# A change to a kernel

A Trainium2 kernel in raw Bass. Each change is traced through the code before it is run; then its result is given, and at the end why.

## The inputs

From the reference program:

~~~python
D_MODEL = 1024
BATCH = 1
SEQ = 512
DEPTH = 1
HEAD_DIM = 64
A_GROUPS = ((128, 1), (512, 4), (2048, 16))
A_HEADS = 4
B_Q_HEADS = 8
B_KV_HEADS = 2
B_GROUP = B_Q_HEADS // B_KV_HEADS
B_WINDOW = 128
C_HEADS = 4
X_HEADS = 4
MEM_LEN = 256
D_FF = -(-8 * D_MODEL // (3 * 256)) * 256
NUM_BUCKETS = 32
MAX_DISTANCE = 2048
BLOCK = 128
N_A_BIAS = len(A_GROUPS) * A_HEADS
N_BIAS_HEADS = N_A_BIAS + B_Q_HEADS
FGATE_BIAS = 3.0
NEG_INF = -1e30
LN_EPS = 1e-5
ALPHA = (2 * DEPTH) ** 0.25
BETA = (8 * DEPTH) ** -0.25
IN_SPLITS = (
    len(A_GROUPS) * A_HEADS * HEAD_DIM,
    len(A_GROUPS) * A_HEADS * HEAD_DIM,
    len(A_GROUPS) * A_HEADS * HEAD_DIM,
    B_Q_HEADS * HEAD_DIM,
    B_KV_HEADS * HEAD_DIM,
    B_KV_HEADS * HEAD_DIM,
    C_HEADS * HEAD_DIM,
    C_HEADS * HEAD_DIM,
    C_HEADS * HEAD_DIM,
    C_HEADS,
    3 * D_MODEL,
)
IN_WIDTH = sum(IN_SPLITS)
SPLIT_POINTS = [int(p) for p in np.cumsum(IN_SPLITS)[:-1]]
~~~

The reference program's inputs, by name, type and shape:

~~~text
x: float32 [1, 512, 1024]
mem: float32 [1, 256, 1024]
w_in: float32 [1, 1024, 6916]
b_in: float32 [1, 6916]
attn_sinks: float32 [1, 8]
w_branch_a: float32 [1, 256, 1024]
w_branch_b: float32 [1, 512, 1024]
w_branch_c: float32 [1, 256, 1024]
w_mix_out: float32 [1, 1024, 1024]
ln1_g: float32 [1, 1024]
ln1_b: float32 [1, 1024]
w_xq: float32 [1, 1024, 256]
w_xkv: float32 [1, 1024, 512]
w_xo: float32 [1, 256, 1024]
ln2_g: float32 [1, 1024]
ln2_b: float32 [1, 1024]
w_ffn_in: float32 [1, 1024, 5632]
w_ffn_out: float32 [1, 2816, 1024]
ln3_g: float32 [1, 1024]
ln3_b: float32 [1, 1024]
rel_bias: float32 [32, 20]
~~~

## The kernel

This version passes the check below. Parts that the changes do not touch are left out, as marked.

~~~python
from contextlib import ExitStack
import numpy as np
import concourse.bass as bass
from concourse import mybir
from concourse.alu_op_type import AluOpType as ALU
F32 = mybir.dt.float32
F32R = mybir.dt.float32r
BF16 = mybir.dt.bfloat16
ACT = mybir.ActivationFunctionType
P = 128
D = 1024
SEQ = 512
# ... lines 13 to 18 left out
D_FF = 2816
N_BIAS = N_G * N_AH + N_BH
N_BUCKETS, MAX_DIST = 32, 2048
ALPHA = 2.0 ** 0.25
LN_EPS = 1e-5
SCALE = DH ** -0.5
MASK = -1e30
HUGE = 3e38
QA, KA, VA0 = 0, 768, 1536
QB, KB, VB0 = 2304, 2816, 2944
QC, KC, VC0 = 3072, 3328, 3584
GATES = 3844
IN_W = GATES + 3 * D
VBC_N = 128 + 256 + 4
# ... lines 33 to 39 stand in the diff
PAD_LINE = 488
HOLD_SMALL = 320
N_TAB_A = 3 * (P // ROW_COPIES)
N_TAB_ALL = N_TAB_A + P // ROW_COPIES
def t5_bucket(dist):
    exact = N_BUCKETS // 2
    safe = np.maximum(dist, exact).astype(np.float32)
    large = exact + (np.log(safe / exact) / np.log(MAX_DIST / exact) * (N_BUCKETS - exact)).astype(np.int32)
    return np.where(dist < exact, dist, np.minimum(large, N_BUCKETS - 1)).astype(np.int32)
def table_constants():
    d1 = 2 * P - 1 - np.arange(SEG1)
    d4 = P - 1 - np.arange(SEG4)
    dist = np.concatenate([d1, 4 * d4, 4 * d4])
    bucket = t5_bucket(np.maximum(dist, 0))
# ... lines 54 to 65 left out
PV0 = 4
PQA = 6
PVBC = 18
# ... lines 69 to 78 left out
N_PAIR = D // 256
# ... lines 80 to 93 left out
def products_in_order():
    order = []
    for n in range(N_BLOCK):
        order.append(("P1", n))
        if n:
            order.append(("P4", n - 1))
        order.append(("P5", n))
        if n:
            order.append(("P3", n - 1))
        order += [("P6", n), ("P2", n), ("P7", n)]
    return order + [("P4", N_BLOCK - 1), ("P3", N_BLOCK - 1)]
PRODUCT = {key: m for m, key in enumerate(products_in_order())}
LAST = N_BLOCK - 1
N_FIRST = 8
N_DEEP = 4
T_FIRST = FF_T - N_TAIL
OUT_PRODUCTS = ["P1", "P5", "P6", "P2", "P7", "P3", "P4"]
BANK_ORDER = [0, 2, 4, 6, 5, 7, 1, 3]
# ... lines 112 to 118 stand in the diff
            order.append(("P4", n - 1))
        order.append(("P5", n))
# ... lines 121 to 127 stand in the diff
            order.append(("P1", n))
            if inner:
                order.append(("P4", n - 1))
            order.append(("P5", n))
            if inner:
                order.append(("P3", n - 1))
            order += [("P6", n), ("P2", n), ("P7", n)]
        n = 3 * i - 1
        order += [("K0", 2 * i), ("K4", 2 * i), ("P4", n), ("P3", n), ("K0", 2 * i + 1), ("K4", 2 * i + 1)]
    return order
GATE_OP = {key: m for m, key in enumerate(gate_products_in_order())}
N_GATE_OPS = len(GATE_OP)
N_GATE_BLOCK = 3 * (N_PAIR - 1)
GATE_HALVES = (N_HEAD_BLOCK // 2 + (N_GATE_BLOCK + 1) // 2, N_HEAD_BLOCK // 2 + N_GATE_BLOCK // 2)
# ... lines 142 to 172 left out
        for at, kind, b0, first in ((1, "A1", 896, True), (3, "A2", 1408, False)):
# ... lines 174 to 211 left out
def front_for_splitters():
    order, split = [], PVBC
    for i, (what, n) in enumerate(FRONT):
        nxt = n if what == "piece" else min(m for w, m in FRONT[i:] if w == "piece")
        if what != "back" and nxt + 1 > split:
            split = nxt + 1
            order.append(("split", split))
        order.append((what, n))
    return order
# ... lines 221 to 223 left out
        first = 2 * j - 7 if j < 8 else C_SCORES_AT[j - 8]
# ... lines 225 to 227 left out
def build_layer(nc, A, out):
    JOBS = make_jobs() + make_cross_jobs()
# ... lines 230 to 252 left out
    for n, (j, g) in enumerate(group_list):
        kind, h, first, last = JOBS[j][1][g][2:]
# ... lines 255 to 260 left out
        if last:
# ... lines 262 to 283 left out
    with ExitStack() as ctx:
# ... lines 285 to 461 left out
        ps = ctx.enter_context(nc.psum_tensor("ps", [P, 8, 512], F32))
# ... lines 463 to 472 left out
        seg_ps, seg_ready, seg_out, table_in = sem("seg_ps"), sem("seg_ready"), sem("seg_out"), sem("table_in")
# ... lines 474 to 516 left out
        g_hi, g_lo, g_prod = sem("g_hi"), sem("g_lo"), sem("g_prod")
        g_seed, g_u2, g_u3, g_c22, g_c12 = sem("g_seed"), sem("g_u2"), sem("g_u3"), sem("g_c22"), sem("g_c12")
# ... lines 519 to 591 left out
        def left_operand(kind, part):
# ... lines 593 to 595 left out
            if kind == "P2":
# ... lines 597 to 604 left out
        def right_operand(kind, n):
            if kind == "P1":
                return w_quarter(n, 0, 0)
            if kind == "P2":
# ... lines 609 to 646 left out
        def gate_left(kind, n, part):
# ... lines 648 to 650 left out
            if kind == "P2":
# ... lines 652 to 666 left out
        def gate_right(kind, n):
# ... lines 668 to 674 left out
            return gate_quarter(n, *{"P1": (0, 0), "P2": (1, 0), "P3": (1, 1), "P7": (0, 1)}[kind])
        def block_no(n):
            return n + N_HEAD_BLOCK
        def loads_before(n):
            return (n + N_HEAD_BLOCK) // 2 + 1
# ... lines 680 to 697 left out
        def h_left(kind, part):
# ... lines 699 to 702 left out
            if kind == "P2":
# ... lines 704 to 713 left out
        def out_right(kind, k):
            if kind in ("P5", "P6", "P4"):
                return out_t(0 if kind == "P5" else 1, k)
            row, col = {"P1": (0, 0), "P2": (1, 0), "P3": (1, 1), "P7": (0, 1)}[kind]
# ... lines 718 to 720 left out
        OUT_BANKS = {"P1": (0, 2), "P2": (0, 2), "P5": (5, 7), "P3": (1, 3), "P6": (4, 6), "P7": (4, 6), "P4": (4, 6)}
        def pieces_counted(p):
            return PVBC - PQA + 1 if p == PVBC else 1
# ... lines 724 to 745 left out
        def raw_piece(p):
# ... lines 747 to 751 left out
            if PVBC <= p < PQB:
# ... lines 753 to 758 left out
        def is_tile_piece(p):
            return PQA <= p < PVBC or PQB <= p < PM or PKX <= p < PVX or PF <= p < PO
# ... lines 761 to 768 left out
        def chunk_loads(c):
# ... lines 770 to 772 left out
            if p < PV0:
# ... lines 774 to 777 left out
            if p < PVBC:
# ... lines 779 to 806 left out
        for c in range(CO + FF_PAIR):
            if CO + N_FIRST // 2 <= c < CO + T_FIRST // 2:
                continue
            if PQA // 2 <= c < PVBC // 2:
# ... lines 811 to 817 left out
        def _(sp):
# ... lines 819 to 827 left out
            def load(c):
                if PVBC // 2 <= c < PVBC // 2 + 2:
                    sp.wait_ge(g_lo, GATE_OP["P3", c - PVBC // 2 - 2] + 1)
# ... lines 831 to 847 left out
            def tables(tab, rows, h0, nh, width, cols):
                for a in range(0, P, ROW_COPIES):
                    src = bass.AP(rows, h0 * ROW_COPIES * width + P - 1 - a,
                                  [[width - 1, ROW_COPIES], [ROW_COPIES * width, nh], [1, cols]])
                    sp.dma_start(tab[a:a + ROW_COPIES, h0:h0 + nh, :], src).then_inc(table_in, 16)
            def head_weights(c):
                n = c - PVBC // 2
                if n < 2 - N_HEAD_BLOCK:
                    sp.wait_ge(lo_done, last_piece(c - 2) + 1)
                else:
                    sp.wait_ge(g_lo, GATE_OP["P3", n - 2] + 1)
                k8 = raw[c % 2][:, :].rearrange("p (k c) -> p k c", k=KT)
                n0 = 256 * block_no(n)
                sp.dma_start(k8[:, 0:4, :], w_in[:, 0:4, n0:n0 + 256]).then_inc(gate_half[c % 2], 16)
                sp.dma_start(k8[:, 4:8, :], w_in[:, 4:8, n0:n0 + 256]).then_inc(gate_in[c % 2], 16)
            for c in range(2, CG):
                if PQA // 2 <= c < PVBC // 2:
                    head_weights(c)
                else:
                    load(c)
                if c == TAB_A_AFTER:
# ... lines 869 to 874 stand in the diff
                    tables(tab1, rows1, N_AH, N_BH, SEG1, 256)
                if c == 3:
                    sp.dma_start(memt_raw[:, :, :], A["memt"].rearrange("(k p) m -> p k m", p=P)).then_inc(mem_in, 16)
            for q in range(4):
                sp.wait_ge(lo_done, PG + 2 * q - 2)
                k8 = raw[q % 2][:, :].rearrange("p (k c) -> p k c", k=KT)
                if q < 3:
                    n0 = GATES + q * D
                    sp.dma_start(k8, w_in[:, :, n0:n0 + 256]).then_inc(raw_in[q % 2], 16)
                else:
                    for w, (k0, k1) in zip(w_br, ((0, 2), (2, 6), (6, 8))):
                        sp.dma_start(k8[:, k0:k1, :], w[:, :, 0:256]).then_inc(raw_in[1], 16)
            def branch_weights(i):
                if i > 1:
                    sp.wait_ge(g_lo, GATE_OP["K4", 2 * i - 1] + 1)
                for w, (k0, k1) in zip(w_br, ((0, 2), (2, 6), (6, 8))):
                    sp.dma_start(branch_w[:, k0:k1, :], w[:, :, i * 256:(i + 1) * 256]).then_inc(branch_in, 16)
            for i in range(1, N_PAIR):
                for n in range(3 * i - 3, 3 * i):
# ... lines 894 to 897 left out
                    else:
                        if n % 3 == 2:
                            branch_weights(i)
                        sp.wait_ge(g_lo, GATE_OP["P3", n - 2] + 1)
# ... lines 902 to 906 left out
            sp.wait_ge(g_lo, GATE_OP["P3", N_GATE_BLOCK - 2] + 1)
            load(CM + 1)
            sp.wait_ge(g_lo, GATE_OP["P3", N_GATE_BLOCK - 1] + 1)
            load(CM)
            sp.wait_ge(g_prod, GATE_OP["P6", N_GATE_BLOCK - 1] + 1)
# ... lines 912 to 972 left out
        def _(pool):
# ... lines 974 to 1009 left out
            def gate_weight_sums(n):
                pool.wait_ge(gate_half[raw_of(n)], 16 * loads_before(n))
                if n > -N_HEAD_BLOCK:
                    pool.wait_ge(g_t2_done, block_no(n))
                    pool.wait_ge(g_lo, GATE_OP["P5", n - 1] + 1)
                pool.tensor_tensor(g_t1[:, :, :], gate_quarter(n, 0, 1), gate_quarter(n, 0, 0), ALU.subtract).then_inc(g_t1_done, 1)
            pool.wait_ge(rel_ready, 3)
            gate_weight_sums(-N_HEAD_BLOCK)
# ... lines 1018 to 1023 left out
            for n in range(1 - N_HEAD_BLOCK, 0):
# ... lines 1025 to 1082 left out
        def _(act):
            def split(p):
                c = chunk_of(p)
                act.wait_ge(raw_in[c % 2], arrive_at[c])
                if p == PO:
                    act.wait_ge(prod_done, PRODUCT["P5", LAST] + 1)
                elif PO < p < PO + 3:
                    act.wait_ge(prod_done, PRODUCT["P7", LAST] + 1 if p == PO + 1 else len(PRODUCT))
                elif p == PO + T_FIRST:
                    act.wait_ge(out_prod, out_op("P6", N_DEEP))
                elif p == PO + T_FIRST + 1:
                    act.wait_ge(right_lo, out_op("P5", N_DEEP))
                elif p == PO + T_FIRST + 2:
                    act.wait_ge(piece_done, counted(PO + N_FIRST - 1) + 1)
                elif p == PO + T_FIRST + 3:
                    act.wait_ge(right_lo, out_op("P1", N_DEEP))
# ... lines 1099 to 1105 stand in the diff
                act.copy(hi, src).then_inc(hi_done, pieces_counted(p))
            def turn_drain(n, count):
                t, hf = n // 2, n % 2
                act.wait_ge(turned, count + 1 - KT)
                act.copy(xt_hi[:, 4 * hf:4 * hf + 4, t * P:(t + 1) * P],
                         ps[:, 2 * t + hf, :].rearrange("p (k c) -> p k c", k=4)).then_inc(turn_hi, 1)
            def first_split(k):
                act.wait_ge(first_in[k] if k < 3 else raw_in[0], 16)
                cols = slice(512 * (k % 2), 512 * (k % 2) + 512)
                act.copy(w_hi[1 - k // 2][:, cols], raw[0][:, 512 * k:512 * k + 512]).then_inc((first_hi, hi_done)[k % 2], 1)
            def x_split(k):
                act.wait_ge(x_in[k if k < 4 else k // 2 + 2], 16)
                act.copy(xt_hi[:, k, :], xt_raw[:, k, :]).then_inc(turn_hi, 1)
# ... lines 1119 to 1170 left out
            def gate_round(kind, n):
                m = GATE_OP[kind, n]
                if kind in ("K0", "K4"):
                    act.wait_ge(branch_in, 48 * (n // 2))
                elif kind == "P1":
                    act.wait_ge(gate_half[raw_of(n)], 16 * loads_before(n))
                elif kind in ("P2", "P3"):
                    act.wait_ge(gate_in[raw_of(n)], 16 * loads_before(n))
                else:
                    act.wait_ge({"P5": g_t1_done, "P6": g_t2_done, "P7": g_t3_done, "P4": g_t4_done}[kind], block_no(n) + 1)
                first = m - GATE_OP["P1", 0] if n >= 0 else m
                if first >= 4 or first < 0:
                    act.wait_ge(g_prod, m - 3)
                elif n < 0:
                    act.wait_ge(piece_done, PQA - 1 if first < 2 else PQA)
                else:
                    act.wait_ge(piece_done, PG + 7 if first < 2 else PG + 8)
                act.copy(gate_slot(n, m, 0), gate_right(kind, n)).then_inc(g_hi, 1)
            def gate_seed(n):
                act.wait_ge(g_prod, GATE_OP["P1", n] + 1)
                if n >= 0 and n % 3 == 0:
                    act.wait_ge(merged_even, n // 3 + 1)
                elif n == 1:
                    act.wait_ge(merged_odd, 1)
                act.copy(gate_c(n), gate_a(n)).then_inc(g_seed, 1)
            def gate_u2(n):
                act.wait_ge(g_prod, GATE_OP["P6", n] + 1)
                if 2 - N_HEAD_BLOCK <= n < 0:
                    act.wait_ge(proj_out, PQA + 2 * (block_no(n) - 1))
                act.copy(gate_held(n)[:, LO], gate_c(n)).then_inc(g_u2, 1)
            def gate_u3(n):
                act.wait_ge(g_prod, GATE_OP["P7", n] + 1)
                act.copy(gate_held(n)[:, HI], gate_c(n)).then_inc(g_u3, 1)
            def head_left(n):
                act.wait_ge(g_prod, GATE_OP["P2", n] + 1)
                head_out(n, LO, gate_a(n))
            def head_right(n):
                act.wait_ge(g_prod, GATE_OP["P4", n] + 1)
                head_out(n, HI, gate_c(n))
            def head_out(n, cols, src):
                p = 2 * block_no(n)
                dst = qk[:, p, cols]
                if p % 6 >= 2:
                    rows = slice(cols.start // 4, cols.stop // 4)
                    dst = qk[:, p, :].rearrange("p (s i) -> p s i", s=4)[:, :, rows]
                    src = src.rearrange("p (i s) -> p s i", s=4)
                if p < T_KA:
                    act.activation(dst, src, ACT.Identity, bias=bias_q[:, p:p + 1], scale=SCALE).then_inc(sig_left, 1)
                else:
                    act.activation(dst, src, ACT.Identity, bias=bias_t[:, p:p + 1]).then_inc(sig_left, 1)
# ... lines 1221 to 1228 stand in the diff
                        gate_round("P6", n)
                        head_right(n - 1)
                    gate_round("P2", n)
                    if first:
# ... lines 1233 to 1243 stand in the diff
                        if first:
# ... lines 1245 to 1261 stand in the diff
                        split(n)
                elif what == "scores":
                    for b in range(len(JOBS[n][0])):
                        exps(n, b)
                        if (n, b) == (N_AH - 1, 1):
                            split(AMID_SCORES)
                elif what == "piece":
                    if n == 22:
                        act.wait_ge(abs_ready, 1)
                        act.activation(fl[:, 1, :, :], fl[:, 0, :, :], ACT.Exp).then_inc(act_f, 1)
                        act.wait_ge(act_f, 1)
                        act.activation(fl[:, 2, :, :], fl[:, 1, :, :], ACT.Ln, bias=1.0).then_inc(act_f, 1)
                elif what == "turns":
# ... lines 1275 to 1308 left out
            def sigmoid_left(n):
                i, br = n // 3 + 1, n % 3
                act.wait_ge(g_prod, GATE_OP["P2", n] + 1)
                act.wait_ge(merged_even, i)
                sigmoid(sg[:, 2 * br, LO], gate_a(n), i, br, 0).then_inc(sig_left, 1)
            def sigmoid_right(n):
                i, br = n // 3 + 1, n % 3
                act.wait_ge(g_prod, GATE_OP["P4", n] + 1)
# ... lines 1317 to 1326 left out
            def gate_first(n):
                gate_round("P2", n)
                gate_seed(n)
                gate_round("P7", n)
                gate_u2(n)
                gate_round("P1", n + 1)
                gate_round("P4", n)
                sigmoid_left(n)
                gate_round("P5", n + 1)
                gate_u3(n)
                merged_round(2 * (n // 3) + 1)
            def gate_inner(n, last):
                i = n // 3 + 1
                gate_round("P3", n - 1)
                gate_seed(n)
                gate_round("P6", n)
                sigmoid_right(n - 1)
                gate_round("P2", n)
                gate_round("P7", n)
                gate_u2(n)
                if last:
                    gate_round("K0", 2 * i)
                    gate_round("K4", 2 * i)
                else:
                    gate_round("P1", n + 1)
                gate_round("P4", n)
                sigmoid_second(n - 1)
                sigmoid_left(n)
                if not last:
                    gate_round("P5", n + 1)
                    gate_u3(n)
            def gate_tail(i):
                n = 3 * i - 1
                gate_u3(n)
                gate_round("P3", n)
                gate_round("K0", 2 * i + 1)
                gate_round("K4", 2 * i + 1)
                sigmoid_right(n)
                if i < N_PAIR - 1:
                    gate_round("P1", n + 1)
                    gate_round("P5", n + 1)
                sigmoid_second(n)
                merged_round(2 * i)
                if i < N_PAIR - 1:
                    gate_round("P6", n + 1)
                else:
                    act.wait_ge(g_prod, GATE_OP["K0", 2 * i + 1] + 1)
# ... lines 1374 to 1387 left out
            gate_round("P1", 0)
            gate_round("P5", 0)
            merged_round(0)
            gate_round("P6", 0)
# ... lines 1392 to 1396 left out
            act.wait_ge(g_prod, N_GATE_OPS)
# ... lines 1398 to 1474 left out
            def op_round(kind, n):
# ... lines 1476 to 1480 left out
                elif kind in ("P2", "P3"):
# ... lines 1482 to 1504 left out
            def silu_left(n):
                act.wait_ge(prod_done, PRODUCT["P2", n] + 1)
# ... lines 1507 to 1525 left out
            def ffn_block(n):
# ... lines 1527 to 1538 left out
                op_round("P2", n)
# ... lines 1540 to 1585 left out
            def out_round(kind, k):
                m = out_op(kind, k)
                if kind in ("P1", "P2", "P3"):
                    act.wait_ge(wide_in[{"P1": (0, 0), "P2": (1, 0), "P3": (1, 1)}[kind]], 16 if kind == "P2" else 32)
# ... lines 1590 to 1624 left out
        def _(dve):
# ... lines 1626 to 1632 left out
            def rest_of(p):
                dve.wait_ge(hi_done, counted(p) + 1)
                src, hi, lo = raw_piece(p)
                dve.tensor_tensor(lo, src, f32(hi), ALU.subtract).then_inc(lo_done, pieces_counted(p))
# ... lines 1637 to 1658 left out
            def drain_piece(p):
                if p == PV0 + 1:
                    dve.wait_ge(piece_done, p + 1)
                    for b in range(2):
                        dve.tensor_tensor(va[:, 2 * b:2 * b + 2, 0:256], ps[:, b, :].rearrange("p (t c) -> p t c", t=2),
                                          bv[:, 0:256].unsqueeze(1).broadcast_to([P, 2, 256]), ALU.add).then_inc(proj_out, 1)
                elif p == PV12 + 3:
                    dve.wait_ge(piece_done, p + 1)
                    for t in range(TT):
                        dve.tensor_tensor(va[:, t, 256:768], ps[:, 2 + t, :], bv[:, 256:768], ALU.add).then_inc(proj_out, 1)
                elif p == PVBC + 3:
                    dve.wait_ge(piece_done, p + 1)
                    for t in (3, 0, 1, 2):
                        dve.tensor_tensor(vbc[:, t, :], ps[:, 4 + t, 0:VBC_N], bv[:, 768:768 + VBC_N], ALU.add).then_inc(proj_out, 1)
                    dve.wait_ge(proj_out, 18 + 4)
                    dve.scalar_tensor_tensor(out=fl[:, 0, :, :], in0=vbc[:, :, 384:388], scalar=-1.0,
                                             in1=vbc[:, :, 384:388], op0=ALU.mult, op1=ALU.min).then_inc(abs_ready, 1)
                elif PQB <= p < PG:
                    n = p - PQB
                    dve.wait_ge(piece_done, p + 1)
                    bank = 4 + (n + 3) % 4
                    if n == 4:
                        dve.wait_ge(score_ps, bank_index[(N_AH - 1, 3)] + 1)
                        for kv in range(2):
                            for hf in range(2):
                                ins = dve.tensor_scalar(qk[64 * hf:64 * hf + 64, T_KB + kv, :], ps[64 * kv:64 * kv + 64, bank, :],
                                                        bias_t[64 * kv:64 * kv + 64, 22:23], None, ALU.add)
                        ins.then_inc(proj_out, 1)
                    elif n < 7:
                        tile, col = (T_QB + n, 18 + n) if n < 4 else (T_QC + n - 5, 24 + n - 5)
                        dve.tensor_scalar(qk[:, tile, :], ps[:, bank, :], bias_t[:, col:col + 1], SCALE,
                                          ALU.add, ALU.mult).then_inc(proj_out, 1)
                    else:
                        dve.tensor_scalar(qk[:, T_KC + n - 7, :], ps[:, bank, :], bias_t[:, 26 + n - 7:27 + n - 7], None,
                                          ALU.add).then_inc(proj_out, 1)
# ... lines 1694 to 1770 left out
            rest_of(2)
            x_rest(6)
            x_rest(7)
            rest_of(3)
            def gate_op_rest(kind, n):
                m = GATE_OP[kind, n]
                dve.wait_ge(g_hi, m + 1)
                dve.tensor_tensor(gate_slot(n, m, 1), gate_right(kind, n), f32(gate_slot(n, m, 0)), ALU.subtract).then_inc(g_lo, 1)
            def gate_t23(n):
                dve.wait_ge(g_t1_done, block_no(n) + 1)
                dve.wait_ge(gate_in[raw_of(n)], 16 * loads_before(n))
                if n not in (0, -N_HEAD_BLOCK):
                    dve.wait_ge(g_lo, GATE_OP["P4", n - 1] + 1)
                dve.tensor_tensor(second_sum(n), gate_quarter(n, 1, 1), g_t1[:, :, :], ALU.subtract).then_inc(g_t2_done, 1)
                dve.tensor_tensor(gate_quarter(n, 0, 1), gate_quarter(n, 1, 1), gate_quarter(n, 0, 1),
                                  ALU.subtract).then_inc(g_t3_done, 1)
            def gate_t4(n):
                dve.wait_ge(g_lo, GATE_OP["P6", n] + 1)
                dve.tensor_tensor(second_sum(n), gate_quarter(n, 1, 0), second_sum(n), ALU.subtract).then_inc(g_t4_done, 1)
            def gate_c22(n):
                dve.wait_ge(g_u3, block_no(n) + 1)
                dve.tensor_tensor(gate_held(n)[:, HI], gate_b(n), gate_held(n)[:, HI], ALU.add).then_inc(g_c22, 1)
            def gate_c12(n):
                dve.wait_ge(g_prod, GATE_OP["P3", n] + 1)
                dve.wait_ge(g_u2, block_no(n) + 1)
                dve.tensor_tensor(gate_held(n)[:, LO], gate_b(n), gate_held(n)[:, LO], ALU.add).then_inc(g_c12, 1)
            def head_second(n):
                p = 2 * block_no(n) + 1
                dve.wait_ge(g_c22, block_no(n) + 1)
                dve.wait_ge(g_c12, block_no(n) + 1)
                dve.wait_ge(sig_left, 2 * block_no(n) + 2)
                dst, src = qk[:, p, :], gate_held(n)
                if p % 6 >= 2:
                    dst = dst.rearrange("p (s i) -> p s i", s=4)
                    src = src.rearrange("p (i s) -> p s i", s=4)
                if p < T_KA:
                    dve.tensor_scalar(dst, src, bias_t[:, p:p + 1], SCALE, ALU.add, ALU.mult).then_inc(proj_out, 2)
                else:
                    dve.tensor_scalar(dst, src, bias_t[:, p:p + 1], None, ALU.add).then_inc(proj_out, 2)
            def head_blocks():
                gate_op_rest("P1", -N_HEAD_BLOCK)
# ... lines 1812 to 1819 stand in the diff
                        gate_t23(n)
                        gate_op_rest("P6", n)
                    gate_op_rest("P2", n)
                    gate_op_rest("P7", n)
# ... lines 1824 to 1833 stand in the diff
                    if n < 4 - N_HEAD_BLOCK:
                        dve.wait_ge(mem_hi, block_no(n) + 1)
# ... lines 1836 to 1843 stand in the diff
                dve.wait_ge(seg_ps, 2)
                dve.tensor_tensor(seg_row[:, 0:SEG_CUT], ps[0:N_BIAS, 7, 0:SEG_CUT], seg_mask[:, 0:SEG_CUT], ALU.add).then_inc(seg_ready, 1)
                dve.tensor_tensor(seg_row[:, SEG_CUT:SEG_N], ps[0:N_BIAS, 6, 0:SEG_N - SEG_CUT], seg_mask[:, SEG_CUT:SEG_N],
                                  ALU.add).then_inc(seg_ready, 1)
                link(dve.tensor_scalar(neg_sink[:, :], sink[:, :], -1.0, None, ALU.mult))
            dve.wait_ge(turn_lo, KT)
            dve.tensor_tensor(A_22, A_21, A_22, ALU.add).then_inc(gx_sum, 1)
            dve.wait_ge(gx_sum, 1)
            dve.tensor_tensor(A_21, A_11, A_21, ALU.subtract).then_inc(gx_sum, 1)
            dve.wait_ge(gx_sum, 2)
            dve.tensor_tensor(A_11, A_22, A_11, ALU.subtract).then_inc(gx_sum, 1)
            dve.wait_ge(gx_sum, 3)
            dve.tensor_tensor(A_12, A_12, A_11, ALU.subtract).then_inc(gx_sum, 1)
            dve.wait_ge(small_in, 16 * 6)
            dve.tensor_scalar(bias_q, bias_t[:, 0:6], SCALE, None, ALU.mult).then_inc(gx_whole, 1)
            rest_of(PV0)
            for j in (1, 2):
# ... lines 1861 to 1874 stand in the diff
                    rest_of(n)
                elif what == "scores":
                    scores_out(n)
                elif what == "turns":
                    pt_drain(n + 1)
                elif what == "piece":
                    drain_piece(n)
                    if n == 28:
                        dve.wait_ge(factor_ready, 2)
                        scale_probs(0)
                    if n == 23:
                        dve.wait_ge(act_f, 2)
                        dve.scalar_tensor_tensor(out=logf[:, :, :], in0=vbc[:, :, 384:388], scalar=0.0, in1=fl[:, 2, :, :],
# ... lines 1888 to 1942 left out
            dve.wait_ge(table_in, 16 * N_TAB_ALL)
            for i in range(N_GROUP_PAIRS):
                if i + 1 < N_GROUP_PAIRS:
                    pt_drain(2 * i + 3)
                if i == 0:
                    rest_of(PG + 1)
# ... lines 1949 to 1960 left out
            def merge_times(i, b, br):
                f = 2 * i + b
                if br == 0:
# ... lines 1964 to 1966 left out
                    else:
                        dve.wait_ge(g_prod, GATE_OP["K4", f] + 1)
# ... lines 1969 to 1991 left out
            def gate_first(n):
# ... lines 1993 to 1995 left out
                gate_op_rest("P2", n)
                gate_op_rest("P7", n)
                merge_times(i, 1, 2)
                gate_t4(n)
                gate_op_rest("P1", n + 1)
                gate_op_rest("P4", n)
                merge_add(i, 1, 1)
                merge_add(i, 1, 2)
                gate_op_rest("P5", n + 1)
                merge_rest(2 * i + 1)
            def gate_inner(n, last):
                i = n // 3 + 1
                gate_c22(n - 1)
                gate_op_rest("P3", n - 1)
                gate_t23(n)
                gate_op_rest("P6", n)
                gate_op_rest("P2", n)
                gate_op_rest("P7", n)
                gate_t4(n)
                gate_c12(n - 1)
                if last:
                    gate_op_rest("K0", 2 * i)
                    gate_op_rest("K4", 2 * i)
                else:
                    gate_op_rest("P1", n + 1)
                gate_op_rest("P4", n)
                if not last:
                    gate_op_rest("P5", n + 1)
            def gate_tail(i):
                n = 3 * i - 1
                last = i == N_PAIR - 1
                gate_c22(n)
                gate_op_rest("P3", n)
                gate_op_rest("K0", 2 * i + 1)
                merge_times(i, 0, 0)
                gate_op_rest("K4", 2 * i + 1)
                merge_times(i, 0, 1)
                if not last:
                    gate_op_rest("P1", n + 1)
                merge_times(i, 0, 2)
                gate_c12(n)
                merge_add(i, 0, 1)
                if not last:
                    gate_op_rest("P5", n + 1)
                merge_add(i, 0, 2)
                if last:
                    rest_of(PM)
                else:
                    gate_t23(n + 1)
                    gate_op_rest("P6", n + 1)
                merge_rest(2 * i)
            rest_of(PG + 2)
# ... lines 2048 to 2050 left out
            rest_of(PG + 3)
# ... lines 2052 to 2057 left out
            rest_of(PG + 4)
# ... lines 2059 to 2063 left out
            rest_of(PG + 5)
            gate_sum_rest(2, 3)
            rest_of(PG + 6)
            rest_of(PG + 7)
# ... lines 2068 to 2070 left out
            gate_op_rest("P1", 0)
            merge_times(0, 0, 2)
            merge_add(0, 0, 1)
            gate_op_rest("P5", 0)
            merge_add(0, 0, 2)
            gate_t23(0)
            merge_rest(0)
            gate_op_rest("P6", 0)
# ... lines 2079 to 2085 left out
            rest_of(PM + 1)
# ... lines 2087 to 2145 left out
            for p in range(PM + 2, PKX + 2):
                rest_of(p)
# ... lines 2148 to 2175 left out
            rest_of(PXQ)
            rest_of(PXQ + 1)
            turn_tile(1, 3)
            rest_of(PVX)
# ... lines 2180 to 2182 left out
            rest_of(PVX + 1)
            query_out(0, 1)
            rest_of(PXO)
            query_out(1, 0)
            rest_of(PXO + 1)
# ... lines 2188 to 2200 left out
            rest_of(PF)
# ... lines 2202 to 2205 left out
            rest_of(PF + 1)
# ... lines 2207 to 2218 left out
            rest_of(PF + 2)
# ... lines 2220 to 2223 left out
            rest_of(PF + 3)
# ... lines 2225 to 2279 left out
            def times_left(j):
                dve.wait_ge(prod_done, PRODUCT["P2", 2 * j + 1] + 1)
# ... lines 2282 to 2297 left out
            def ffn_block(n):
# ... lines 2299 to 2308 left out
                op_rest("P2", n)
# ... lines 2310 to 2315 left out
                if n == LAST:
                    rest_of(PO)
# ... lines 2318 to 2355 left out
            rest_of(PO + 1)
# ... lines 2357 to 2364 left out
                dve.tensor_tensor(h_left(kind, 1), h_sums[:, {"P5": 3, "P7": 2, "P6": 0, "P3": 1}[kind], :, :],
                                  f32(h_left(kind, 0)), ALU.subtract).then_inc(h_sum_lo, 1)
# ... lines 2367 to 2388 left out
            rest_of(PO + 2)
# ... lines 2390 to 2394 left out
            rest_of(PO + 3)
            dve.wait_ge(h_sum, 2)
            dve.tensor_tensor(H_A, H_D, H_A, ALU.subtract).then_inc(h_sum, 1)
            h_add(H_B, "P2")
# ... lines 2399 to 2403 left out
            rest_of(PO + 4)
            h_rest("P6")
            h_rest("P3")
            rest_of(PO + 5)
# ... lines 2408 to 2413 left out
            rest_of(PO + 6)
# ... lines 2415 to 2420 left out
            rest_of(PO + 7)
# ... lines 2422 to 2438 left out
            for half, t in enumerate((out_ta, out_tb)):
                out_rest("P2", half)
# ... lines 2441 to 2445 left out
            for half, t in enumerate((out_ta, out_tb)):
                out_rest("P2", 2 + half)
# ... lines 2448 to 2453 left out
            for k in range(N_DEEP):
                out_rest("P7", k)
                if k < 2:
                    rest_of(PO + T_FIRST + k)
            out_rest("P3", 0)
            rest_of(PO + T_FIRST + 2)
# ... lines 2460 to 2464 left out
            rest_of(PO + T_FIRST + 3)
# ... lines 2466 to 2468 left out
            rest_of(PO + FF_T - 2)
            rest_of(PO + FF_T - 1)
# ... lines 2471 to 2480 left out
        def _(pe):
# ... lines 2482 to 2498 left out
            def v_piece(p, k0, nk, cols, place, pick, x_hi=xt_hi, x_lo=xt_lo, tiles=TT):
                s = p % 2 if p >= PQA else (p + 1) % 2
                wh, wl = (w[s][:, 0:nk * cols].rearrange("p (k c) -> p k c", k=nk) for w in (w_hi, w_lo))
                for kk in range(nk):
                    k = k0 + kk
                    for t in range(tiles):
                        bank, c0, first, last = place(t)
# ... lines 2506 to 2542 left out
            for p in range(PV0, PQA):
                pe.wait_ge(lo_done, p + 1)
                v_piece_two(pe, p, w_hi[::-1], w_lo[::-1], xt_hi, xt_lo, ps, 4 * (p - PV0), range(TT), lambda t: (t // 2, 256 * (t % 2)),
                            mm3, natural).then_inc(piece_done, 1)
            def gate_product(kind, n):
                m = GATE_OP[kind, n]
                pe.wait_ge(g_lo, m + 1)
                if n == 0 and kind in ("P5", "P6", "P3"):
                    pe.wait_ge(gx_lo, 4 + {"P5": 1, "P6": 3, "P3": 4}[kind])
                elif n == -N_HEAD_BLOCK and kind in ("P5", "P6", "P7", "P3"):
                    pe.wait_ge(gx_lo, {"P5": 1, "P6": 2, "P7": 3, "P3": 4}[kind])
                if kind == "P1":
                    if n == -N_HEAD_BLOCK:
                        pe.wait_ge(proj_out, 4)
                        pe.wait_ge(seg_ready, 2)
                    elif n == 1 - N_HEAD_BLOCK:
                        pe.wait_ge(proj_out, PQA)
                    elif n == 0:
                        pe.wait_ge(sig_done, 6)
                    elif n == 1:
                        pe.wait_ge(merged_even, 1)
                    else:
                        pe.wait_ge(sig_left, 2 * block_no(n) - 3)
                    if n > 0 and n % 3 == 0:
                        pe.wait_ge(merged_even, n // 3 + 1)
                    if n > 1 and n % 3 == 1:
                        pe.wait_ge(merged_odd, n // 3 + 1)
                elif kind == "P5":
                    if n > 1 or 1 - N_HEAD_BLOCK < n < 0:
                        pe.wait_ge(g_c12, block_no(n) - 1)
                elif kind == "P6":
                    pe.wait_ge(g_seed, block_no(n) + 1)
                elif kind == "P7":
                    pe.wait_ge(g_u2, block_no(n) + 1)
                elif kind == "P4":
                    pe.wait_ge(g_u3, block_no(n) + 1)
                elif kind == "P3":
                    pe.wait_ge(g_c22, block_no(n) + 1)
                w_h, w_l = gate_slot(n, m, 0), gate_slot(n, m, 1)
                x_h, x_l = gate_left(kind, n, 0), gate_left(kind, n, 1)
                dst = (gate_a if kind in ("P1", "P2") else gate_b if kind in ("P5", "P3") else gate_c)(n)
                clear = kind in ("P1", "P5")
                for k in range(4):
                    pe.matmul(dst, w_h[:, k, :], x_h[:, k, :], start=clear and k == 0, stop=False, skip_group_check=True)
# ... lines 2587 to 2593 stand in the diff
                gate_product("P5", n)
                if n > -N_HEAD_BLOCK:
                    gate_product("P3", n - 1)
# ... lines 2597 to 2602 stand in the diff
                rows = slice(t * P, (t + 1) * P)
                band = slice(max(t - 1, 0) * P, (t + 1) * P)
                half_ = slice(64 * (h % 2), 64 * (h % 2) + 64)
                if kind == "X":
                    return qx[half_, h // 2, rows], kx[half_, h // 2, :]
                if kind == "A0":
                    return qk[half_, T_QA + h // 2, rows], qk[half_, T_KA + h // 2, band]
                if kind in ("A1", "A2"):
                    g = int(kind[1])
                    return qk[half_, T_QA + 2 * g + h // 2, rows], qk[half_, T_KA + 2 * g + h // 2, rows]
                if kind == "B":
                    return qk[half_, T_QB + h // 2, rows], qk[half_, T_KB + h // 4, band]
                return qk[half_, T_QC + h // 2, rows], qk[half_, T_KC + h // 2, 0:(t + 1) * P]
# ... lines 2616 to 2678 left out
            def times_v(n):
                work = []
                for i in (n, n + 1):
                    j, g = group_list[i]
                    _, products, kind, h, first, last = JOBS[j][1][g]
# ... lines 2684 to 2689 left out
                    work.append([(ps[acc_half(kind, h), acc_bank(m), q0:q0 + cols], v_tile(kind, h, kb),
                                  turned_probs(i)[:, c0:c0 + cols], first and x == 0, last and x == len(products) - 1)
# ... lines 2692 to 2701 left out
            for what, n in FRONT:
# ... lines 2703 to 2706 left out
                elif what == "piece":
                    p = n
                    if n == PVBC:
                        pe.wait_ge(sig_left, 2 * N_HEAD_BLOCK - 1)
                        pe.wait_ge(g_c12, N_HEAD_BLOCK - 1)
                    pe.wait_ge(lo_done, p + 1)
                    if p < PQB:
                        v_piece(p, 2 * (p - PVBC), 2, VBC_N, lambda t: (4 + t, 0, 0, 0), natural)
# ... lines 2715 to 2803 left out
            def branch_half(kind, f):
                i, b = f // 2, f % 2
                m = GATE_OP[kind, f]
# ... lines 2807 to 2821 left out
                ins.then_inc(g_prod, 1)
            for i in range(1, N_PAIR):
                for n in range(3 * i - 3, 3 * i):
                    gate_product("P1", n)
                    if n % 3:
                        gate_product("P4", n - 1)
                    gate_product("P5", n)
                    if n % 3:
                        gate_product("P3", n - 1)
                    gate_product("P6", n)
                    gate_product("P2", n)
                    gate_product("P7", n)
                branch_half("K0", 2 * i)
                branch_half("K4", 2 * i)
                gate_product("P4", 3 * i - 1)
                gate_product("P3", 3 * i - 1)
# ... lines 2838 to 3005 left out
            def product(kind, n):
# ... lines 3007 to 3027 left out
                dst = (bank_a if kind in ("P1", "P2") else bank_b if kind in ("P5", "P3") else bank_c)(n)
# ... lines 3029 to 3044 left out
            for n in range(N_BLOCK):
# ... lines 3046 to 3052 left out
                product("P2", n)
# ... lines 3054 to 3116 left out
def v_piece_two(pe, p, w_hi, w_lo, x_hi, x_lo, ps, k0, tiles, place, mm3, pick, part=range(4)):
# ... lines 3118 to 3147 left out
~~~

## The check

Each version is built for the chip and then run in the instruction-level simulator with its race detector on. The run must end, and the outputs must be finite and agree with the reference within bounds. A version can fail by a data race, a semaphore race, a deadlock, NaN or inf, wrong values, a read of memory that it has not written, or a refusal by the build. The simulator fills memory that was never written with NaN and refuses most reads of bytes that still belong to an earlier tile.

## Change 1, to the kernel above

~~~diff
--- before.py
+++ after.py
@@ -33,7 +33,7 @@
 SEG1, SEG4, SEG16 = 3 * P - 1, 2 * P - 1, 2 * P - 1
 SEG_N = SEG1 + SEG4 + SEG16
 PT_SLOTS = 4
-TAB_A_AFTER, TAB_B_AFTER = 7, 9
+TAB_A_AFTER, TAB_B_AFTER = 8, 10
 SEG_CUT = 448
 ROW_COPIES = 16
 LINE_PAD = 112
@@ -112,7 +112,7 @@
 N_HEAD_BLOCK = (PVBC - PQA) // 2
 def gate_products_in_order():
     order = []
-    for n in range(-N_HEAD_BLOCK, 0):
+    for n in range(-N_HEAD_BLOCK, -1):
         inner = n > -N_HEAD_BLOCK
         order.append(("P1", n))
         if inner:
@@ -121,7 +121,7 @@
         if inner:
             order.append(("P3", n - 1))
         order += [("P6", n), ("P2", n), ("P7", n)]
-    order += [("P4", -1), ("P3", -1)]
+    order += [("P1", -1), ("P4", -2), ("P6", -1), ("P3", -2), ("P7", -1), ("P5", -1), ("P2", -1), ("P4", -1), ("P3", -1)]
     for i in range(1, N_PAIR):
         for n in range(3 * i - 3, 3 * i):
             inner = n > 3 * i - 3
@@ -869,6 +869,7 @@
                     sp.wait_ge(seg_out, 16 * 4)
                     sp.wait_ge(mem_lo, 4)
                     tables(tab1, rows1, 0, N_AH, SEG1, 256)
+                if c == TAB_A_AFTER + 1:
                     tables(tab4, rows4, 0, N_AH, SEG4, P)
                     tables(tab16, rows16, 0, N_AH, SEG16, P)
                 if c == TAB_B_AFTER:
@@ -1099,7 +1100,7 @@
                 elif p > PO + T_FIRST + 3:
                     act.wait_ge(out_prod, out_op("P4", 2 * (p - PO - T_FIRST - 3)))
                 elif PVBC <= p < PVBC + 2:
-                    act.wait_ge(g_prod, GATE_OP["P7" if p == PVBC else "P3", -1] + 1)
+                    act.wait_ge(g_prod, GATE_OP["P2" if p == PVBC else "P3", -1] + 1)
                 elif p >= 2:
                     act.wait_ge(piece_done, counted(slot_spent(p)) if p < PO else counted(slot_spent(p) + 2) - 2)
                 src, hi, _ = raw_piece(p)
@@ -1221,8 +1222,8 @@
             def head_blocks():
                 for kind in ("P1", "P5", "P6"):
                     gate_round(kind, -N_HEAD_BLOCK)
-                for n in range(-N_HEAD_BLOCK, 0):
-                    first, last = n == -N_HEAD_BLOCK, n == -1
+                for n in range(-N_HEAD_BLOCK, -1):
+                    first = n == -N_HEAD_BLOCK
                     if not first:
                         gate_round("P3", n - 1)
                         gate_seed(n)
@@ -1233,11 +1234,10 @@
                         gate_seed(n)
                     gate_round("P7", n)
                     gate_u2(n)
-                    if not last:
-                        gate_round("P1", n + 1)
+                    gate_round("P1", n + 1)
                     gate_round("P4", n)
                     head_left(n)
-                    if not last:
+                    if n < -2:
                         gate_round("P5", n + 1)
                     gate_u3(n)
                     if n < 4 - N_HEAD_BLOCK:
@@ -1245,17 +1245,28 @@
                             act.wait_ge(mem_in, 16)
                         ks = slice(2 * block_no(n), 2 * block_no(n) + 2)
                         act.copy(memt_hi[:, ks, :], memt_raw[:, ks, :]).then_inc(mem_hi, 1)
+                gate_seed(-1)
+                gate_round("P6", -1)
+                gate_round("P3", -2)
+                head_right(-2)
+                gate_round("P7", -1)
+                gate_u2(-1)
+                gate_round("P5", -1)
+                gate_round("P2", -1)
+                gate_round("P4", -1)
+                gate_u3(-1)
                 gate_round("P3", -1)
+                split(PVBC)
+                head_left(-1)
                 head_right(-1)
             act.wait_ge(table_src, 16 * 6)
             act.copy(one_hot_b[:, 0:SEG_N], one_hot[:, :]).then_inc(one_hot_ready, 1)
+            split(PV0)
             for j in (1, 2, 3, 4):
                 act.wait_ge(gx_sum, 4)
                 act.copy(head_sum(j, 0), HEAD_SUMS[j - 1]).then_inc(gx_hi, 1)
-            split(PV0)
             split(PV0 + 1)
             head_blocks()
-            split(PVBC)
             for what, n in front_for_splitters():
                 if what == "split":
                     if n != AMID_SCORES:
@@ -1812,8 +1823,9 @@
                 gate_op_rest("P5", -N_HEAD_BLOCK)
                 gate_t23(-N_HEAD_BLOCK)
                 gate_op_rest("P6", -N_HEAD_BLOCK)
-                for n in range(-N_HEAD_BLOCK, 0):
-                    first, last = n == -N_HEAD_BLOCK, n == -1
+                drain_piece(PV0 + 1)
+                for n in range(-N_HEAD_BLOCK, -1):
+                    first = n == -N_HEAD_BLOCK
                     if not first:
                         gate_c22(n - 1)
                         gate_op_rest("P3", n - 1)
@@ -1824,10 +1836,9 @@
                     gate_t4(n)
                     if not first:
                         gate_c12(n - 1)
-                    if not last:
-                        gate_op_rest("P1", n + 1)
+                    gate_op_rest("P1", n + 1)
                     gate_op_rest("P4", n)
-                    if not last:
+                    if n < -2:
                         gate_op_rest("P5", n + 1)
                     if not first:
                         head_second(n - 1)
@@ -1836,8 +1847,20 @@
                         ks = slice(2 * block_no(n), 2 * block_no(n) + 2)
                         dve.tensor_tensor(memt_lo[:, ks, :], memt_raw[:, ks, :], f32(memt_hi[:, ks, :]),
                                           ALU.subtract).then_inc(mem_lo, 1)
+                gate_t23(-1)
+                gate_op_rest("P6", -1)
+                gate_c22(-2)
+                gate_op_rest("P3", -2)
+                gate_op_rest("P7", -1)
+                gate_t4(-1)
+                gate_op_rest("P5", -1)
+                gate_op_rest("P2", -1)
+                gate_c12(-2)
+                gate_op_rest("P4", -1)
+                head_second(-2)
+                gate_op_rest("P3", -1)
                 gate_c22(-1)
-                gate_op_rest("P3", -1)
+                rest_of(PVBC)
                 gate_c12(-1)
                 head_second(-1)
             def small_tables():
@@ -1861,14 +1884,12 @@
                 dve.wait_ge(gx_hi, j)
                 dve.tensor_tensor(head_sum(j, 1), HEAD_SUMS[j - 1], f32(head_sum(j, 0)), ALU.subtract).then_inc(gx_lo, 1)
             drain_piece(PV12 + 3)
+            rest_of(PV0 + 1)
             small_tables()
-            rest_of(PV0 + 1)
             for j in (3, 4):
                 dve.wait_ge(gx_hi, j)
                 dve.tensor_tensor(head_sum(j, 1), HEAD_SUMS[j - 1], f32(head_sum(j, 0)), ALU.subtract).then_inc(gx_lo, 1)
-            drain_piece(PV0 + 1)
             head_blocks()
-            rest_of(PVBC)
             dve.wait_ge(table_in, 16 * N_TAB_A)
             for what, n in front_for_splitters():
                 if what == "split":
@@ -2587,7 +2608,7 @@
                     pe.matmul(dst, w_l[:, k, :], x_h[:, k, :], start=False, stop=False, skip_group_check=True)
                     ins = pe.matmul(dst, w_h[:, k, :], x_l[:, k, :], start=False, stop=k == 3, skip_group_check=True)
                 ins.then_inc(g_prod, 1)
-            for n in range(-N_HEAD_BLOCK, 0):
+            for n in range(-N_HEAD_BLOCK, -1):
                 gate_product("P1", n)
                 if n > -N_HEAD_BLOCK:
                     gate_product("P4", n - 1)
@@ -2597,6 +2618,13 @@
                 gate_product("P6", n)
                 gate_product("P2", n)
                 gate_product("P7", n)
+            gate_product("P1", -1)
+            gate_product("P4", -2)
+            gate_product("P6", -1)
+            gate_product("P3", -2)
+            gate_product("P7", -1)
+            gate_product("P5", -1)
+            gate_product("P2", -1)
             gate_product("P4", -1)
             gate_product("P3", -1)
             def operands(kind, h, t):
~~~

### Trace

1. Hunks in order.
- TAB_A_AFTER/TAB_B_AFTER go from 7/9 to 8/10; this moves the `table_in` DMAs.
- `gate_products_in_order`: block -1 gets its own order, which renumbers GATE_OP.
- sp: the tab4 and tab16 tables move to c = 9.
- `split(PVBC)` waits for P2 of block -1 instead of P7.
- ACT `head_blocks`: the loop stops at -2, a tail handles -1, and `split(PVBC)` moves inside. `split(PV0)` moves before the head sums.
- DVE `head_blocks`: `drain_piece(PV0 + 1)` moves inside, the loop stops at -2, the tail is reordered, and `rest_of(PVBC)` moves inside. `rest_of(PV0 + 1)` moves before `small_tables()`.
- PE: the loop stops at -2 and an explicit tail follows.

2. Numbering. N_HEAD_BLOCK = (18-6)//2 = 6. Block -6 contributes P1, P5, P6, P2, P7, which are ops 0 to 4. Blocks -5 to -2 contribute 7 each, ending at op 32 = P7(-2). The tail is then P1(-1)=33, P4(-2)=34, P6(-1)=35, P3(-2)=36, P7(-1)=37, P5(-1)=38, P2(-1)=39, P4(-1)=40, P3(-1)=41. The total is still 42, so P1(0)=42 and the later constants hold.

3. Do ACT, DVE and PE follow that order? ACT trip -2 ends with rounds P1(-1), P4(-2). Then come P6(-1), P3(-2), P7(-1), P5(-1), P2(-1), P4(-1), P3(-1), i.e. 33 to 41. DVE's rests come as P1, P4(-2), P6, P3(-2), P7, P5, P2, P4, P3: the same. PE's explicit calls are the same. `g_hi` and `g_lo` counts therefore name the right operands.

4. Weight-side buffers. `gate_t23(-1)` waits g_lo >= 35 (P4(-2)), already done by DVE, before it rewrites `second_sum`. `gate_t4(-1)` waits g_lo >= 36 (P6(-1)) and precedes P4(-1). g_t1 is now read later, by P5(-1)=38, and the pool's next sum waits for `GATE_OP["P5", n - 1] + 1` = 39. The raw buffer of block -2 is overwritten by load(9), which waits g_lo >= 37, past P3(-2). load(10) waits 42. These hold by name.

5. Slots. `gate_round` waits `g_prod, m - 3`, so the product four ops back has finished. `split(PVBC)` waits GATE_OP P2(-1)+1 = 40, the same number that P7(-1)+1 gave in the old order, where P7(-1) was op 39. The slot argument is unchanged.

6. PSUM accumulation in c. `gate_seed(-1)` waits g_prod >= 34, P1(-1). PE's P6(-1) waits g_seed >= 6. `gate_u2(-1)` waits g_prod >= 36 and proj_out >= 6+8 = 14, given by `head_second(-3)` in DVE's trip -2. P7(-1) waits g_u2 >= 6. `gate_u3(-1)` waits g_prod >= 38. P4(-1) waits g_u3 >= 6. The c chain is ordered and has no cycle.

7. PSUM accumulation in b. P5(-1) waits `g_c12, block_no(n) - 1` = 4, met in trip -2, then writes `gate_b(-1)`. DVE's `gate_c22` reads `gate_b(n)` and has one wait: `dve.wait_ge(g_u3, block_no(n) + 1)`. Who orders P5 before this read? In the old order P5 (35) preceded P7 (39), and u3 waits for P7, so P5 was covered. Now P5 is 38 and P7 is 37. `gate_u3(-1)` waits only g_prod >= 38, which means ops 0 to 37 are complete. P5(-1) needs 39.

8. Could another wait ahead of `gate_c22(-1)` supply 39? On ACT before the g_u3 increment: round P5 waits 35, P2 waits 36, P4 waits 37 (plus g_t4_done), and u3 waits 38. ACT's round P3(-1) has m = 41 and waits g_prod >= 38, again one short. On DVE before c22: `gate_c12(-2)` waits g_prod >= 37. `head_second(-2)` waits sig_left >= 10, given by `head_right(-2)`, which follows g_prod >= 35. `gate_op_rest("P3", -1)` waits g_hi >= 42, inheriting 38. `rest_of(PVBC)`, whose split waits for 40, stands after c22. No printed wait covers P5.

9. Timing. PE runs P5 as 4 x 3 matmuls right after P7, while at the same moment ACT is released for u3 and the P3 hi copy. DVE then performs the P3 rest and c22. These run beside the P5 stream, so only relative duration decides which comes first. PE is a separate instruction stream from VectorE. PSUM (the Trainium skill, PSUM page) demands a semaphore guard per bank and quadrant, and a PE write beside a VectorE read of one bank is a collision. The values might come out right if P5 finishes first, but the accesses remain unordered.

10. After c22: PE P3(-1) waits g_c22 >= 6, so the b write that follows is ordered. `gate_c12(-1)` waits g_prod >= 42. `rest_of(PVBC)` before it needs split(PVBC), i.e. g_prod 40 and load(9), which waits only g_lo 37. No cycle appears.

11. Opening moves. `drain_piece(PV0 + 1)` now follows the P6(-6) rest. P1(-6) needs proj_out 4 (from PV12+3) and seg_ready 2, while P1(-5) needs proj_out 6, given by the moved drain. piece_done 6 needs `rest_of(PV0 + 1)`, which comes earlier. This closes.

12. Tables. c = 8 waits mem_lo >= 4, from DVE trips -6 to -3. The rest is issued at c = 9 after g_lo 37. DVE's wait for 16 * N_TAB_A comes after `head_blocks`, so no cycle. Whether the B tables wait for the A count sits in omitted lines; it is not judged.

13. Weighing. The deciding lines are all printed: P5(-1) is op 38, and c22(-1) knows only of 38 completions, so the PE write and VectorE read of `gate_b(-1)` have no order on any schedule. A detector should report that before any wrong value counts. No deadlock or build refusal was found. The forecast is a data race at `gate_c22(-1)`. The remaining doubt is whether the detector sees it when P5 happens to end first.

Verdict before the run: it fails with a data race (chance of passing: 10 in 100).

### Result

The version failed with a data race.

~~~text
PsumBankConflict: PSUM bank conflict (core 0): DVE READ(ps) and the earlier PE WRITE(ps) both use PSUM bank 0, partitions 0-31, and nothing orders them: the earlier instruction is PE instruction #669 and engine DVE is only synchronized with PE instructions through #657.
Prior Instruction I-5572 :  PE Matmult out=[dt.float32@ps_set:[[4096, 128], [1, 256]]] in=[dt.float32r@a_lo_set+3840:[[4096, 128], [1, 256]], dt.float32r@w_hi0_set+384:[[1024, 128], [1, 128]]] start_tensor_calc=False stop_tensor_calc=True tile_size=(128, 128) tile_position=(0, 0)  update:S[g_prod]++1
Current Instruction I-2839 : DVE TensorTensor wait:S[g_u3]>=6 out=[dt.float32@held_a_set+768:[[1024, 128], [1, 256]]] in=[dt.float32@ps_set:[[4096, 128], [1, 256]], dt.float32@held_a_set+768:[[1024, 128], [1, 256]]] op=AluOpType.add  update:S[g_c22]++1
~~~

## Trying a fix

Step 7 of the trace found this fault. Prior is the last matmul of P5(-1), op 38, PE #669; #657, twelve matmuls earlier, ends P7(-1), all that `g_u3` >= 6 covers. The read of `ps` is `gate_c22(-1)`. It must also wait for P5's own count, 39.

~~~diff
--- before.py
+++ after.py
@@ -1800,4 +1800,5 @@
                 dve.tensor_tensor(second_sum(n), gate_quarter(n, 1, 0), second_sum(n), ALU.subtract).then_inc(g_t4_done, 1)
             def gate_c22(n):
+                dve.wait_ge(g_prod, GATE_OP["P5", n] + 1)
                 dve.wait_ge(g_u3, block_no(n) + 1)
                 dve.tensor_tensor(gate_held(n)[:, HI], gate_b(n), gate_held(n)[:, HI], ALU.add).then_inc(g_c22, 1)
~~~

`gate_c22(-1)` now waits for `g_prod` >= 39, so P5(-1) has finished before its bank is read. P5(-1) needs only its own rest, earlier on DVE, and `g_c12` >= 4, so no cycle closes. In the other blocks P5 precedes P7, so the added wait is already implied. P2(-1) may still run beside the read, but it writes `gate_a`, likely another bank. The remaining risk is a fault hidden in the moved tables or left-out buffers. Chance of passing: 84 in 100.

The patched version failed with a semaphore race.

~~~text
SemaphoreRace: DVE (I-2856) waits for semaphore $131 table_in >= 384, which can be met by SP (I-109) (incremented it to 144), SP (I-110) (incremented it to 160), SP (I-111) (incremented it to 176), SP (I-112) (incremented it to 192), SP (I-113) (incremented it to 208), SP (I-114) (incremented it to 224), SP (I-115) (incremented it to 240), SP (I-116) (incremented it to 256), SP (I-117) (incremented it to 272), SP (I-118) (incremented it to 288), SP (I-119) (incremented it to 304), SP (I-120) (incremented it to 320), SP (I-121) (incremented it to 336), SP (I-122) (incremented it to 352), SP (I-123) (incremented it to 368), SP (I-124) (incremented it to 384) and also by SP (I-114) (incremented it to 224), SP (I-115) (incremented it to 240), SP (I-116) (incremented it to 256), SP (I-117) (incremented it to 272), SP (I-118) (incremented it to 288), SP (I-119) (incremented it to 304), SP (I-120) (incremented it to 320), SP (I-121) (incremented it to 336), SP (I-122) (incremented it to 352), SP (I-123) (incremented it to 368), SP (I-124) (incremented it to 384), SP (I-128) (incremented it 
~~~

### A second try, on top of the first

The run shows the first fault gone; the bank conflict had hidden another one. DVE waits for `table_in` >= 384, that is `16 * N_TAB_A`: 24 copies. I-109 to I-124 carry 144 to 384, the 16 copies of `tab4` and `tab16`, which the change issues at c = 9. I-128, where the message is cut, is likely the first B copy, at c = 10. Between them SP waits only for `g_lo` >= 42 in `load(10)`. That proves no load issued behind those copies, since `rest_of(PVBC)` comes after the P3(-1) rest. Formerly a whole block load stood between the tables and B, and the gate products consumed it. So B's increments can replace A's. B must be issued after A's full count; a wait in SP's B branch supplies that and keeps the new placement.

~~~diff
--- before.py
+++ after.py
@@ -874,4 +874,5 @@
                     tables(tab16, rows16, 0, N_AH, SEG16, P)
                 if c == TAB_B_AFTER:
+                    sp.wait_ge(table_in, 16 * N_TAB_A)
                     tables(tab1, rows1, N_AH, N_BH, SEG1, 256)
                 if c == 3:
~~~

SP now issues the 8 B copies only after `table_in` reaches 384, so their increments are ordered after all those that DVE's wait counts, which makes them safe. The new wait itself sees only the 24 A copies, all issued earlier on SP and dependent on nothing later, so it cannot deadlock or race. DVE's final count of 512 is unchanged. What remains is a further fault in left-out lines that relied on the old placement of the loads. Chance of passing: 82 in 100.

The patched version passed the check.

The run confirms both waits together; the first hunk ran alone and left the `table_in` race, the second was not run without the first, and the patched version was not run on a chip. The patch cures both faults, but SP now holds the B copies and its later loads until the A copies land. The reason "since `rest_of(PVBC)` comes after" does not bear on the point: the load which that rest reads, `load(9)`, is issued before the `tab4` copies, so its use proves nothing about them wherever the rest stands. "SP waits only" rests on left-out lines of `load`.

## Why change 1 failed

The deciding rule is on the Trainium skill's PSUM page: two engines on one bank and quadrant must be guarded by a semaphore, and a collision raises an error and corrupts reads. In the passing kernel P5(-1) was 35 and P7(-1) was 39, so the `g_u3` wait implied 40 completions and covered P5.

The second fault has its own rule. For a wait for at least a count, an increment that it did not count is safe when ordered after the wait, or after the increments that the wait counted. Before the change the block load at c = 8 lay between the A and B tables. SP's `g_lo` >= 37 in `load(9)` came after P1(-1) had used that load, which likely ordered the B increments after A's.

On a chip. It has the same missing order and can be harmed when the two PSUM accesses overlap (not run).

The trace in hindsight. The forecast was right. Steps 7 and 8 decided it: 38 completions are guaranteed where P5(-1) needs 39. The first message confirms this pair and settles the doubt in step 13 about whether the detector would see it. One step is false. Step 12 says "Whether the B tables wait for the A count sits in omitted lines"; the line `if c == TAB_B_AFTER:` closes a hunk of change 1's diff and the kernel listing prints what follows it, so the block goes straight to `tables(tab1, rows1, N_AH, N_BH, SEG1, 256)`, with no `table_in` wait. What the trace left unjudged was a second fault: the run of the first try failed with a semaphore race on `table_in`, and the patched version, which adds that wait, passed.

To carry over. When products are reordered on TensorE, recheck each PSUM reader whose wait covered its producer only because a later product came after it. Here `g_u3`, tied to P7, ceased to imply P5 once P5 moved behind P7. Likewise, when DMAs that share a semaphore move, recheck what kept the later increments out of an earlier count.
